# A change to a kernel

A Trainium2 kernel in raw Bass. Each change is traced through the code before it is run; then its result is given, and at the end why.

## The inputs

From the reference program:

~~~python
D_MODEL = 1024
BATCH = 1
SEQ = 512
DEPTH = 2
GRID_W = 64
CTX_LEN = 256
N_MIXERS = 4
MIX_DIFF, MIX_GMLP, MIX_NATTEN, MIX_FOURIER = 0, 1, 2, 3
CTX_READERS = (MIX_DIFF, MIX_NATTEN)
EPS = 1e-6
NEG_INF = -1e30
ROPE_BASE = 10000.0
DA_HEADS = 8
DA_HEAD_DIM = 64
DA_V_DIM = 2 * DA_HEAD_DIM
DA_WIDTH = DA_HEADS * DA_V_DIM
DA_Q_BLOCK = 128
GM_CHUNK = 128
GM_GROUPS = 8
GM_WIDTH = 2 * D_MODEL
GM_GROUP_DIM = GM_WIDTH // GM_GROUPS
NA_HEADS = 16
NA_HEAD_DIM = D_MODEL // NA_HEADS
NA_WIDTH = NA_HEADS * NA_HEAD_DIM
NA_WIN_R = 8
NA_WIN_C = 16
NA_COL_BLOCK = 16
NA_COL_BAND = 2 * NA_COL_BLOCK
FN_GROUPS = 4
N_EXPERTS = 16
EXPERT_DIM = D_MODEL
EC_CAPACITY_FACTOR = 2
kernel_name = 'hybrid_diffusion_trunk'
_drawn_inputs = setup_inputs
def setup_inputs(seed: int = 0) -> dict:
    key = jax.random.key(seed)
    keys = iter(jax.random.split(key, 40))
    def nrm(shape, scale):
        return jax.random.normal(next(keys), shape, jnp.float32) * scale
    def gain(shape):
        return 1.0 + nrm(shape, 0.02)
    n_a, n_b, n_c, n_d = [len(range(kind, DEPTH, N_MIXERS)) for kind in range(N_MIXERS)]
    d = D_MODEL
    return {
        'x': nrm((BATCH, SEQ, d), 1.0),
        'c': nrm((BATCH, d), 1.0),
        'ctx': nrm((BATCH, CTX_LEN, d), 1.0),
        'c_ctx': nrm((d,), 1.0),
        'ada_w': nrm((DEPTH, d, 6 * d), 0.5 * d ** -0.5),
        'ada_b': nrm((DEPTH, 6 * d), 0.01),
        'mixer_norm_g': gain((DEPTH, d)),
        'moe_norm_g': gain((DEPTH, d)),
        'router_w': nrm((DEPTH, d, N_EXPERTS), d ** -0.5),
        'moe_w_gate': nrm((DEPTH, N_EXPERTS, d, EXPERT_DIM), d ** -0.5),
        'moe_w_up': nrm((DEPTH, N_EXPERTS, d, EXPERT_DIM), d ** -0.5),
        'moe_w_down': nrm((DEPTH, N_EXPERTS, EXPERT_DIM, d), EXPERT_DIM ** -0.5),
        'da_w_in': nrm((n_a, d, 3 * DA_WIDTH), d ** -0.5),
        'da_lambda_q1': nrm((n_a, DA_HEAD_DIM), 0.1),
        'da_lambda_k1': nrm((n_a, DA_HEAD_DIM), 0.1),
        'da_lambda_q2': nrm((n_a, DA_HEAD_DIM), 0.1),
        'da_lambda_k2': nrm((n_a, DA_HEAD_DIM), 0.1),
        'da_subln_g': gain((n_a, DA_V_DIM)),
        'da_w_out': nrm((n_a, DA_WIDTH, d), DA_WIDTH ** -0.5),
        'gm_w_in': nrm((n_b, d, 2 * GM_WIDTH), d ** -0.5),
        'gm_v_g': gain((n_b, GM_WIDTH)),
        'gm_w_s': nrm((n_b, GM_GROUPS, GM_CHUNK, GM_CHUNK), GM_CHUNK ** -0.5),
        'gm_b_s': 1.0 + nrm((n_b, GM_GROUPS, GM_CHUNK), 0.02),
        'gm_w_out': nrm((n_b, GM_WIDTH, d), GM_WIDTH ** -0.5),
        'na_w_in': nrm((n_c, d, 3 * NA_WIDTH), d ** -0.5),
        'na_rpb': nrm((n_c, NA_HEADS, 2 * NA_WIN_R - 1, 2 * NA_WIN_C - 1), 0.1),
        'na_w_out': nrm((n_c, NA_WIDTH, d), NA_WIDTH ** -0.5),
        'fn_w_out': nrm((n_d, d, d), d ** -0.5),
        'final_norm_g': gain((d,)),
    }
def setup_inputs(seed=0):
    import zlib
    import numpy as np
    out = dict(_drawn_inputs(seed))
    spreads = {}
    factors = {'ada_b': 3.028,
     'mixer_norm_g': 6.823,
     'moe_norm_g': 6.159,
     'da_lambda_q1': 6.556,
     'da_lambda_k1': 8.0,
     'da_lambda_q2': 6.363,
     'da_lambda_k2': 8.0,
     'da_subln_g': 8.0,
     'gm_v_g': 8.0,
     'gm_b_s': 8.0,
     'final_norm_g': 2.719}
    for name, (base, spread) in spreads.items():
        noise = np.random.default_rng([zlib.crc32(name.encode()), seed]).standard_normal(out[name].shape)
        drawn = base * np.exp(spread * noise) if base else spread * noise
        out[name] = jnp.asarray(drawn.astype(out[name].dtype))
    for name, factor in factors.items():
        out[name] = (out[name] * factor).astype(out[name].dtype)
    return out
~~~

## The kernel

This version passes the check below. Parts that the changes do not touch are left out, as marked.

~~~python
from contextlib import ExitStack
import numpy as np
import concourse.bass as bass
from concourse import mybir
F32 = mybir.dt.float32
F32R = mybir.dt.float32r
BF16 = mybir.dt.bfloat16
I32 = mybir.dt.int32
ALU = mybir.AluOpType
ACT = mybir.ActivationFunctionType
AX = mybir.AxisListType
P = 128
D = 1024
DT = D // P
SEQ = 512
TT = SEQ // P
CTX = 256
CT = CTX // P
KEYS = CTX + SEQ
KT = KEYS // P
GRID_W = 64
EPS = 1e-6
HEADS = 8
HD = 64
# ... lines 25 to 27 left out
GROUPS = 8
NE = 16
CAP = 64
KB = 1024
R_C, R_CC, R_MIX, R_MOE, R_FIN, R_SUB, R_VG, R_N = 0, 8, 16, 32, 48, 56, 57, 73
# ... lines 33 to 36 left out
    rows, cols = (t // GRID_W).astype(np.float32), (t % GRID_W).astype(np.float32)
# ... lines 38 to 46 left out
    ident = np.eye(P, dtype=np.float32)
    tri = np.triu(np.ones((P, P), np.float32))
    slots = np.broadcast_to(np.arange(1, CAP + 1, dtype=np.float32), (P, CAP))
    select = np.tile(np.eye(32, dtype=np.float32), (4, 1))
    return np.ascontiguousarray(np.concatenate([cos, sin, ident, tri, slots, select], axis=1))
def build(nc, ctx, t, out):
    base = 16512
    def at(name, kb, shape, dt=F32):
        return nc.alloc_sbuf_tensor_at(name, shape, dt, offset=base + int(kb * KB))
    cursor = [16 * KB]
    def small(name, shape, dt=F32):
        a = nc.alloc_sbuf_tensor_at(name, shape, dt, offset=base + cursor[0])
        size = int(np.prod(shape[1:])) * (2 if dt == BF16 else 4)
        cursor[0] += (size + 31) // 32 * 32
        assert cursor[0] <= 26 * KB
        return a
    def sem(name):
# ... lines 64 to 70 stand in the diff
    tri = small("tri", [P, P], BF16)
    ones_b = small("ones_b", [P, P], BF16)
    CT1 = small("CT1", [P, R_N])
    CT2 = small("CT2", [P, 96])
    silu_c = small("silu_c", [P, DT, 32])
    MOD = small("MOD", [P, 2, 48])
    MODC = small("MODC", [P, 16])
    coef = small("coef", [P, 5, DT])
# ... lines 79 to 86 left out
    ny = small("ny", [P, HEADS * TT])
# ... lines 88 to 93 left out
    AFF = small("AFF", [P, TT, NE])
    PM = small("PM", [P, TT, NE])
    MB = small("MB", [P, TT, NE], BF16)
    LG = small("LG", [P, TT, NE])
# ... lines 98 to 102 left out
    CXT = at("CXT", 82, [P, DT, CTX])
    SQ0 = at("SQ0", 90, [P, DT, SEQ])
    SQC = at("SQC", 111, [P, DT, CTX])
    DGC = at("DGC", 119, [P, CT, P])
# ... lines 107 to 112 stand in the diff
    H0h = at("H0h", 122, [P, DT, KEYS], F32R)
    H0l = at("H0l", 146, [P, DT, KEYS], F32R)
    RA, RW_ = 8, 3
    rawa = [at(f"rawa_{i}", 26 + 4 * i, [P, 1024]) for i in range(RA)]
# ... lines 117 to 119 left out
    QF = at("QF", 58, [P, HEADS, SEQ])
    KF = at("KF", 74, [P, HEADS, KEYS])
    VF = at("VF", 98, [P, KT, D])
    COS = at("COS", 198, [P, SEQ])
    SIN = at("SIN", 200, [P, SEQ])
    QT = at("QT", 202, [P, KEYS])
    RT = at("RT", 205, [P, SEQ])
    ADS = small("ADS", [P, SEQ])
# ... lines 128 to 132 left out
    E = [at(f"E{i}", 162 + 6 * i, [P, 2, KEYS]) for i in range(4)]
    OSQ = [at(f"OSQ{i}", 156 + 0.5 * i, [P, P]) for i in range(2)]
    VB = [at(f"VB{i}", (46, 157)[i], [P, KT, P]) for i in range(2)]
    OF = at("OF", 26, [P, HEADS, SEQ])
    DGA = [at("DGA0", 42, [P, TT, P]), at("DGA1", 44, [P, TT, P])]
# ... lines 138 to 142 left out
    WR = 6
    ring = [at(f"ring_{i}", 26 + 16 * i, [P, 4, D]) for i in range(WR)]
    XTM = at("XTM", 122, [P, TT, D])
    ACC = at("ACC", 154, [P, DT, SEQ])
# ... lines 147 to 152 stand in the diff
    M8 = at("M8", 204, [NE, 8])
    XS = at("XS", 170, [P, DT, P])
    OH = at("OH", 178, [P, TT, P])
# ... lines 156 to 159 left out
    YS = at("YS", 188, [P, D])
    YH = at("YH", 192, [P, D], F32R)
    YL = at("YL", 196, [P, D], F32R)
# ... lines 163 to 172 stand in the diff
    stgh = [at(f"stgh_{i}", 106 + 8 * i, [P, 2, 512], F32R) for i in range(2)]
# ... lines 174 to 180 left out
    GT = at("GT", 204, [P, 512])
# ... lines 182 to 187 stand in the diff
    SCP = [sc_a, sc_b]
    PB = [bank[0][:, :], bank[1][:, :]] + [s[:, 512 * i:512 * i + 512] for s in SCP for i in range(3)]
# ... lines 190 to 193 left out
    s_const = sem("constants_ready")
# ... lines 195 to 197 left out
    s_xtT = sem("stream_blocks_transposed")
    s_xtc = sem("stream_blocks_copied")
    s_aland = [sem(f"ada_landed_{i}") for i in range(RA)]
    s_wland = [sem(f"w_landed_{i}") for i in range(RW_)]
    s_ada = sem("ada_piece_used")
    s_ads = sem("ada_sums_copied")
    s_adt = sem("ada_sums_transposed")
    s_mod = sem("modulation_ready")
    s_coef = sem("norm_coefficients_ready")
# ... lines 207 to 213 stand in the diff
        def __getitem__(self, name):
            return self.sems[name]
# ... lines 216 to 222 stand in the diff
    s_evq = sem("q_sums_copied")
    s_evk = sem("k_sums_copied")
    s_evv = sem("v_sums_copied")
# ... lines 226 to 238 left out
        def link(self, ins):
            ins.then_inc(self.s, 1)
            self.n = self.n + 1
            self.eng.wait_ge(self.s, self.n)
    HEAD_PIECES = 16
    STEP = []
    for n, extra in enumerate((3, 3, 3, 3, 4, 0)):
        STEP.append(("w", n // 2, n % 2))
        done = sum(kind == "a" for kind, _, _ in STEP)
# ... lines 248 to 251 left out
        src = t[name] if len(t[name].shape) == 1 else t[name].rearrange("a n -> (a n)")
        rows = src.rearrange("(r p) -> r p", p=P)
# ... lines 254 to 262 left out
    def three(out_, wh, wl, xh, xl, first, last, **kw):
# ... lines 264 to 277 stand in the diff
        mm.then_inc(done, 1)
    def rsqrt(ch, sums, n, scale):
        v, y, a = nv[:, 0:n], ny[:, 0:n], na[:, 0:n]
        ch.link(nc.vector.tensor_scalar(v, sums, scale, EPS, ALU.mult, ALU.add))
        ch.link(nc.vector.tensor_scalar(y.bitcast(I32), v.bitcast(I32), 1, None, ALU.logical_shift_right))
        ch.link(nc.vector.tensor_scalar(y.bitcast(I32), y.bitcast(I32), -1.0, float(0x5F3759DF), ALU.mult, ALU.add))
        for _ in range(3):
# ... lines 285 to 293 stand in the diff
            if ready is not None:
                act.wait_ge(ready[0], ready[1](d))
            nc.scalar.activation(sq[:, d, 0:tokens], src[:, d, 0:tokens], ACT.Square).then_inc(N["squares"], 1)
# ... lines 297 to 311 stand in the diff
                    if kind == "w":
                        k = step * 6 + m * 2 + half
                        sp.wait_ge(s_lo, body * 12 + (k + 1))
                        src = t["da_w_in"][0, half * 512:half * 512 + 512, :].rearrange("(a p) n -> p a n", p=P)
                        sp.dma_start(raww[k % RW_][:, :, :], src[:, :, bass.ds(body * 512 + (m * D + step * 256), 256)]
                                     ).then_inc(s_wland[k % RW_], 16)
                    else:
                        k = step * 16 + m
                        sp.wait_ge(s_ada, body * 32 + (HEAD_PIECES + k - RA + 1))
                        kt, c0 = m // 2, (step + 1) * 2048 + m % 2 * 1024
# ... lines 322 to 344 stand in the diff
        pe.wait_ge(s_xload, 16)
        for n in range(12):
            if n == 8:
                pe.wait_ge(s_cload, 16)
            if n >= 4:
                pe.wait_ge(s_xtc, n - 3)
            for j in range(4):
                c = (n - 8) * 2 + j // 2
# ... lines 353 to 370 stand in the diff
    def pe_projections(pe):
        with pe.Fori(0, 2) as body:
            for step in range(2):
                for kind, m, half in STEP:
                    if kind == "a":
# ... lines 376 to 382 stand in the diff
                    pe.wait_ge(s_lo, body * 12 + (RW_ + k + 1))
                    for j in range(4):
                        kt, first, last = half * 4 + j, half == 0 and j == 0, half == 1 and j == 3
                        if m == 0:
                            pe.wait_ge(*nx("lo", kt + 1))
# ... lines 388 to 403 left out
                        else:
                            for i in range(KT):
                                if first and i == 0:
                                    pe.wait_ge(s_evv, body * 6 + (step * 3 + 1))
                                if first and i in (2, 4):
                                    pe.wait_ge(s_evq, body * 4 + (step * 2 + i // 2))
                                c = slice(i * P, i * P + P)
                                mm = three(PB[(6, 0, 1)[i // 2]][:, i % 2 * 256:i % 2 * 256 + 256], H0h[:, kt, c],
                                           H0l[:, kt, c], wh[:, j, :], wl[:, j, :], first and i % 2 == 0, last,
# ... lines 413 to 422 stand in the diff
        act.wait_ge(s_rowT, 1)
# ... lines 424 to 430 stand in the diff
        act.wait_ge(s_lamr, 1)
        nc.scalar.activation(lam_s[:, 2:4], lam_s[:, 0:2], ACT.Exp).then_inc(s_lam, 1)
        act_squares(act, nx, XT, SQ0, SEQ, (s_xtc, lambda d: d + 1))
        act_squares(act, nc_, CXT, SQC, CTX, (s_xtc, lambda d: 9 + d // 2))
        act.wait_ge(s_ada, 16)
        nc.scalar.activation(ADS[:, :], PB[7], ACT.Copy).then_inc(s_ads, 1)
        for N, u, c0 in ((nx, U0, CTX), (nc_, UC0, 0)):
# ... lines 438 to 440 left out
    def act_projections(act):
# ... lines 442 to 452 left out
        with act.Fori(0, 2) as body:
            for step in range(2):
# ... lines 455 to 459 left out
                for j in range(3, 6):
                    hi(body, k + j)
                for h in range(2):
# ... lines 463 to 470 stand in the diff
        ch.link(nc.vector.scalar_tensor_tensor(coef[:, n, :], scale_cols, 1.0, gain_cols, ALU.add, ALU.mult))
# ... lines 472 to 478 stand in the diff
            dve.wait_ge(s_xtT, n + 1)
            dst = XT[:, n, :] if n < 8 else CXT[:, 2 * (n - 8):2 * (n - 8) + 2, :].rearrange("p a n -> p (a n)")
            nc.vector.tensor_copy(dst, PB[n % 4]).then_inc(s_xtc, 1)
        dve.wait_ge(s_lam, 1)
        ch.link(nc.vector.scalar_tensor_tensor(neg_lam[:, :], lam_s[:, 3:4], -LAM_INIT, lam_s[:, 2:3], ALU.add,
# ... lines 484 to 503 stand in the diff
        dve.wait_ge(s_mod, 1)
        dve.wait_ge(s_unit, 2 * DT)
        for N, u, n, c0, B in ((nx, U0, 0, CTX, MOD[:, 0, :]), (nc_, UC0, 1, 0, MODC[:, :])):
            for d in range(DT + 1):
                if d < DT:
                    nc.vector.tensor_scalar(u[:, d, :], u[:, d, :], coef[:, n, d:d + 1], B[:, d:d + 1], ALU.mult,
                                            ALU.add).then_inc(N["scaled"], 1)
# ... lines 511 to 515 left out
    def dve_projections(dve):
        with dve.Fori(0, 2) as body:
            for step in range(2):
                for r in range(4):
# ... lines 520 to 535 left out
                    nc.vector.tensor_tensor(dst, dst, RT[:, :], ALU.add).then_inc(s_rope, 1)
                dve.wait_ge(s_pw, body * 12 + (step * 6 + 8))
                for i, b in enumerate((6, 0, 1)):
                    dst = VF[:, 2 * i:2 * i + 2, bass.ds(body * 512 + step * 256, 256)]
                    nc.vector.tensor_scalar(dst, PB[b].rearrange("p (a n) -> p a n", a=2), 1.0, None, ALU.mult).then_inc(
                        s_evv, 1)
# ... lines 542 to 548 stand in the diff
        nc.gpsimd.memset(ones_b[:, 0:32], 1.0).then_inc(s_lo, RW_)
        nc.gpsimd.memset(ones_b[:, 32:64], 1.0).then_inc(s_pw, 2)
        nc.gpsimd.memset(ones_b[:, 64:96], 1.0).then_inc(s_evv, 3)
# ... lines 552 to 573 left out
    s_zero = sem("q_zeros_written")
# ... lines 575 to 584 left out
    s_at = sem("transposes_copied")
# ... lines 586 to 592 stand in the diff
    SLOTS = HEADS * TT
# ... lines 594 to 612 left out
        return not isinstance(base, int) or (base + h) * TT + qt >= late
# ... lines 614 to 620 stand in the diff
# ... lines 621 to 650 left out
            if due(base, h, qt, 3):
# ... lines 652 to 654 left out
                for kt in range(KT):
                    mm = nc.tensor.matmul(PB[1][:, PV0:PV0 + P], v[:, kt, :], AT[(qt - 3) % 2][:, kt, :],
                                          start=(kt == 0), stop=(kt == KT - 1), skip_group_check=True)
                mm.then_inc(s_pv, 1)
        over_heads(pe, slot)
# ... lines 660 to 666 stand in the diff
# ... lines 667 to 669 left out
                src = PB[0].rearrange("p (a n) -> p a n", a=4)
                nc.scalar.activation(AT[qt % 2][:, 0:4, :], src, ACT.Copy).then_inc(s_at, 1)
# ... lines 672 to 694 left out
    def dve_split_hi(head, b, parts):
        q = QF[:, head, :].rearrange("p a n -> p (a n)")
        k = KF[:, head, :].rearrange("p a n -> p (a n)")
        steps = ((Qh[b][0:HD, 0, :], q[0:HD, :]), (Qh[b][HD:P, 1, :], q[HD:P, :]), (Kh[b][:, :], k))
        for n in parts:
            nc.vector.tensor_scalar(*steps[n], 1.0, None, ALU.mult).then_inc(s_qkh, 1)
    def dve_attention(dve):
        dve.wait_ge(s_rope, 1 + 16)
        dve.wait_ge(s_pw, PROJ_PW)
        for i in range(2):
# ... lines 705 to 714 stand in the diff
# ... lines 715 to 723 left out
            if due(base, h, qt, 1):
# ... lines 725 to 736 left out
                nc.vector.scalar_tensor_tensor(e[:, 0, :], e[:, 1, :], row_ratio[:, par, 1:2], e[:, 0, :], ALU.mult,
                                               ALU.add).then_inc(s_comb, 1)
            if qt < 3 and due(base, h, qt, -TT):
                need(dve, s_qkl, base * 3 + 3 * h)
                dve_split_hi(bass.ds(base + (h + 1), 1), 1 - h, (qt,))
# ... lines 742 to 751 stand in the diff
            k = KF[:, head, :].rearrange("p a n -> p (a n)")
            for n, (dst, src, hi) in enumerate(((Ql[b][0:HD, 0, :], q[0:HD, :], Qh[b][0:HD, 0, :]),
# ... lines 754 to 758 left out
                nc.gpsimd.tensor_tensor(dst, src, hi, ALU.subtract).then_inc(s_qkl, 1)
            pool.wait_ge(s_qkl, count + 3)
        def v_of_head(b, columns, count):
# ... lines 762 to 768 stand in the diff
            for h in range(2):
                lo(bass.ds(body * 2 + h, 1), body * 6 + 3 * h, h)
# ... lines 771 to 774 left out
    s_olo = sem("w_out_lo_ready")
    s_opw = sem("w_out_piece_used")
# ... lines 777 to 880 left out
    PAIRS = NE // 2
    PIECES = 12
    class Signals:
# ... lines 884 to 897 left out
        landed = [sem(f"ring_landed_{i}") for i in range(WR)]
# ... lines 899 to 902 left out
        def __call__(self, name, n, slot=None):
            if name == "land":
                return self.landed[slot], n + self.layer * (PAIRS * PIECES // WR * 16)
            return self.sems[name], n + self.layer * self.KINDS[name][1]
    ME = [Signals(0), Signals(1)]
    RING = [[ring[(i + 2) % WR] for i in range(WR)], ring]
    def over_pairs(eng, pair):
        pair(0, True, False)
# ... lines 911 to 917 stand in the diff
            src = t[name][L, bass.ds(i * 2 + r // 6, 1), r % 2 * 512:r % 2 * 512 + 512, :]
            sp.dma_start(RING[L][r % WR][:, :, :], src.rearrange("e (a p) n -> p (e a) n", p=P)).then_inc(
                S["land"][r % WR], 16)
# ... lines 921 to 926 stand in the diff
        with sp.Fori(1, PAIRS) as i:
            for r in range(PIECES):
                sp.wait_ge(*S("used", i * PIECES + (r - WR + 1)))
                load(i, r)
    FREE = [(4, 5, 6, 7, 0, 1, 2, 3), (0, 1, 2, 3, 4, 5, 6, 7)]
# ... lines 932 to 937 stand in the diff
        for d in range(DT):
# ... lines 939 to 941 left out
            pe.wait_ge(*N("squares", d + 1))
            mm = nc.tensor.matmul(PB[F[0]][h:h + 32, :], ones[:, 0:32], SQ[:, d, :], start=(d < 4), stop=(d >= 4))
        mm.then_inc(S["parts"], 1)
        small = PB[F[5]]
# ... lines 946 to 967 left out
        for i in range(TT):
            mm = nc.tensor.transpose(PB[F[6]][0:NE, i * P:i * P + P], AFF[:, i, :], ident[:, :])
# ... lines 970 to 978 stand in the diff
            for j in range(i + 1):
                mm = nc.tensor.matmul(PB[F[5]][:, i * NE:i * NE + NE], tri[:, :] if j == i else ones_b[:, :],
                                      MB[:, j, :], start=(i == 0), stop=(j == i), skip_group_check=True)
        mm.then_inc(S["rank"], 1)
# ... lines 983 to 988 stand in the diff
                mm = nc.tensor.matmul(PB[4 + d // 4][:, d % 4 * P:d % 4 * P + P], XTM[:, j, d * P:d * P + P],
                                      OH[:, j, :], start=(d % 4 == 0 and j == 0), stop=(j == TT - 1),
                                      skip_group_check=True)
# ... lines 992 to 1006 left out
        S = ME[L]
# ... lines 1008 to 1063 left out
    def act_moe_head(act, L, N, added):
        S, F = ME[L], FREE[L]
# ... lines 1066 to 1068 left out
        def tokens(n):
            act.wait_ge(*S("hb", n + 1))
            i, half = n % TT, n // TT * 512
            nc.scalar.activation(XTM[:, i, half:half + 512], PB[F[BLOCK[n % 4]]], ACT.Copy,
                                 scale=ny[:, i:i + 1]).then_inc(S["tm"], 1)
# ... lines 1074 to 1076 left out
        tokens(0)
        act.wait_ge(*S("afft", 1))
# ... lines 1079 to 1084 stand in the diff
        act.wait_ge(*S("gath", count))
        for d in range(4):
            ins = nc.scalar.activation(XS[:, d, :], PB[4][:, d * P:d * P + P], ACT.Identity,
                                       bias=MOD[:, L, 24 + d:25 + d], scale=coef[:, 2 + 2 * L, d:d + 1])
        ins.then_inc(S["xsa"], 1)
    def act_moe(act, L):
        S = ME[L]
# ... lines 1092 to 1133 left out
        S = ME[L]
# ... lines 1135 to 1146 left out
    def dve_moe_head(dve, ch, L, N, added):
        S, F = ME[L], FREE[L]
        dve.wait_ge(*S("parts", 1))
        nc.vector.tensor_copy(SUMC[:, :], PB[F[0]]).then_inc(S["pc0"], 1)
        sums = PB[F[5]]
# ... lines 1152 to 1167 left out
        for i in range(TT):
            ins = nc.vector.tensor_scalar(AFF[:, i, :], LG[:, i, :], st4[:, 0, i:i + 1], None, ALU.mult)
        ins.then_inc(S["aff"], 1)
        dve.wait_ge(*S("wk", 1))
        for n in range(CAP // 8):
            ch.link(nc.vector.max(M8[:, :], WK[:, :]))
# ... lines 1174 to 1180 stand in the diff
        ch.link(nc.vector.tensor_tensor(PM[:, :, :], PB[F[5]][:, 0:TT * NE].rearrange("p (a n) -> p a n", a=TT),
                                        MB[:, :, :], ALU.mult))
# ... lines 1183 to 1188 stand in the diff
        for d in range(4, DT):
            ins = nc.vector.tensor_scalar(XS[:, d, :], PB[5][:, (d - 4) * P:(d - 3) * P], coef[:, 2 + 2 * L, d:d + 1],
                                          MOD[:, L, 24 + d:25 + d], ALU.mult, ALU.add)
        ins.then_inc(S["xsb"], 1)
    def dve_moe(dve, L):
        S = ME[L]
# ... lines 1195 to 1200 left out
                nc.vector.tensor_tensor(ACC[:, d, :], PB[6 + d % 2], ACC[:, d, :], ALU.add).then_inc(S["acc"], 1)
# ... lines 1202 to 1238 left out
    s_wc = sem("spatial_weights_copied")
# ... lines 1240 to 1247 left out
    def sp_gmlp(sp):
# ... lines 1249 to 1254 left out
        for n in range(V_PIECES + U_PIECES + O_PIECES):
# ... lines 1256 to 1260 left out
            else:
                m = n - V_PIECES - U_PIECES
                src = t["gm_w_out"][0, m % 8 * 256:m % 8 * 256 + 256, m // 8 * 512:m // 8 * 512 + 512]
            sp.dma_start(rawg[n % RAWG][:, :, :], src.rearrange("(a p) n -> p a n", p=P)).then_inc(
                s_gland[n % RAWG], 16)
    def pool_gmlp(pool):
        for n in range(V_PIECES + U_PIECES + O_PIECES):
            pool.wait_ge(s_ghi, n + 1)
# ... lines 1269 to 1284 stand in the diff
                        kt = 2 * n + j
                        pe.wait_ge(*ng("lo", kt + 1))
# ... lines 1287 to 1337 left out
    def act_gmlp(act):
# ... lines 1339 to 1344 left out
        for d in range(DT):
            act.wait_ge(*ng("scaled", d + 1))
# ... lines 1347 to 1353 stand in the diff
            act.wait_ge(s_gused, 4 * c + 4)
            v = V1[:, 4 * c:4 * c + 4, i, :]
            src = PB[4 * (c % 2) + i].rearrange("p (a n) -> p a n", a=4)
            nc.scalar.activation(v, src, ACT.Gelu_apprx_tanh).then_inc(s_gel, 1)
# ... lines 1358 to 1366 left out
        for n in range(2, V_PIECES + U_PIECES + O_PIECES):
# ... lines 1368 to 1373 left out
                    u_tile(c - 4, i)
# ... lines 1375 to 1388 stand in the diff
                nc.vector.scalar_tensor_tensor(H1l[:, d - 1, :], U1[:, d - 1, :], MOD[:, 1, d - 1:d],
                                               H1h[:, d - 1, :], ALU.add, ALU.subtract).then_inc(ng["lo"], 1)
# ... lines 1391 to 1414 left out
        for d in range(DT):
            if d % 4 == 0:
# ... lines 1417 to 1424 stand in the diff
    s_fo = sem("final_second_halves_ready")
# ... lines 1426 to 1434 stand in the diff
            nc.scalar.activation(FO[:, n // 2, 512:1024], PB[n], ACT.Copy, scale=ny[:, n // 2:n // 2 + 1]).then_inc(
                s_fo, 1)
    def dve_final(dve, ch):
        for d in range(DT):
# ... lines 1439 to 1445 stand in the diff
            dve.wait_ge(s_ft, n + 1)
# ... lines 1447 to 1458 stand in the diff
                pe.wait_ge(s_fny, 1)
# ... lines 1460 to 1469 left out
    def before_experts_0(sp):
        def before(r):
            if r == 0:
                sp.wait_ge(s_qkl, 3 * HEADS)
                sp.wait_ge(s_vb, HEADS)
            elif r == 4:
                sp_out_projection(sp, (7,))
                sp.wait_ge(s_ohl, HEADS)
            elif r == 5:
                sp.wait_ge(s_osp, HEADS)
                sp.wait_ge(s_olo, 2)
        return before
    def before_experts_1(sp):
        def before(r):
            if r == 0:
                sp.wait_ge(s_gused, V_PIECES + U_PIECES)
            elif r == 2:
                sp.wait_ge(s_sv, GW // P)
            elif r == 4:
                sp.wait_ge(s_gl, GW // P)
            elif r == 5:
                sp.wait_ge(s_gused, V_PIECES + U_PIECES + O_PIECES)
        return before
    block = ctx.enter_context(nc.Block())
    @block.sync
# ... lines 1495 to 1503 stand in the diff
        pe_head(pe)
# ... lines 1505 to 1527 left out
        ch = Chain(dve, s_dve)
# ... lines 1529 to 1566 left out
~~~

## The check

Each version is built for the chip and then run in the instruction-level simulator with its race detector on. The run must end, and the outputs must be finite and agree with the reference within bounds. A version can fail by a data race, a semaphore race, a deadlock, NaN or inf, wrong values, a read of memory that it has not written, or a refusal by the build. The simulator fills memory that was never written with NaN and refuses most reads of bytes that still belong to an earlier tile. The race detector takes semaphore waits and drains, with what follows from them, as order. Queue order serves between TensorE's matmuls and transposes, except in the row-tile case below; on another engine it does not order a compute instruction's write after an earlier compute instruction's read, whatever the distance. It also counts as data races, when nothing orders them, two engines on one PSUM bank and 32-partition quadrant, reads included; two matmuls from different row tiles of one tiling mode into one bank and quadrant; and two Pool instructions in which different Q7 cores both read or both write the same 16 partitions, the cores being counted from each operand's start partition. A wait on an engine's compute instruction covers its earlier compute instructions. Most reads of SBUF or PSUM bytes last written under another tensor's name are refused, padding included.

## Change 1, to the kernel above

~~~diff
--- before.py
+++ after.py
@@ -64,7 +64,6 @@
         return ctx.enter_context(nc.semaphore(name))
     XT = at("XT", 0, [P, DT, SEQ])
     ident = small("ident", [P, P])
-    ident_r = small("ident_r", [P, P], F32R)
     ones = small("ones", [P, P])
     slots = small("slots", [P, CAP])
     select = small("select", [P, 32])
@@ -107,6 +106,8 @@
     ROWS1 = at("ROWS1", 106, [R_N, P])
     ROWS2 = at("ROWS2", 107, [96, P])
     TRI0 = at("TRI0", 108, [P, P])
+    ROWX = at("ROWX", 202, [P, SEQ])
+    ROWC = at("ROWC", 204, [P, CTX])
     U0 = at("U0", 58, [P, DT, SEQ])
     UC0 = at("UC0", 74, [P, DT, CTX])
     DG0 = at("DG0", 109, [P, TT, P])
@@ -147,6 +148,7 @@
     SQ = at("SQ", 170, [P, DT, SEQ])
     SUMC = at("SUMC", 186, [P, SEQ])
     LOGC = at("LOGC", 188, [P, SEQ])
+    adap = [at(f"adap_{i}", (190, 194, 138, 142, 146, 150)[i], [P, 1024]) for i in range(6)]
     rw_pad = at("rw_pad", 206, [P, DT, 32])
     WK = at("WK", 200, [NE, SEQ])
     MKT = at("MKT", 202, [NE, SEQ])
@@ -163,10 +165,11 @@
     H1h = at("H1h", 26, [P, DT, SEQ], F32R)
     H1l = at("H1l", 42, [P, DT, SEQ], F32R)
     U1 = at("U1", 58, [P, DT, SEQ])
-    SQ1 = at("SQ1", 74, [P, DT, SEQ])
+    SQ1 = at("SQ1", 78, [P, DT, SEQ])
     DG1 = at("DG1", 94, [P, TT, P])
+    ROWG = at("ROWG", 96, [P, SEQ])
     RW1 = at("RW1", 58, [P, TT, D])
-    WSR = at("WSR", 90, [P, GROUPS, P])
+    WSR = at("WSR", 74, [P, GROUPS, P])
     UT = at("UT", 90, [P, 4, SEQ])
     WST = at("WST", 98, [P, GROUPS, P])
     BSB = at("BSB", 102, [P, GROUPS, P])
@@ -182,6 +185,7 @@
     FG = at("FG", 26, [P, DT, SEQ])
     FO = at("FO", 42, [P, TT, D])
     FSQ = at("FSQ", 58, [P, DT, SEQ])
+    ROWF = at("ROWF", 74, [P, SEQ])
     bank = [ctx.enter_context(nc.psum_tensor(f"bank{i}", [P, 512], F32)) for i in range(2)]
     sc_a = ctx.enter_context(nc.psum_tensor("sc_a", [P, 1536], F32))
     sc_b = ctx.enter_context(nc.psum_tensor("sc_b", [P, 1536], F32))
@@ -207,7 +211,7 @@
     s_dve = sem("vector_chain")
     s_act = sem("scalar_chain")
     class Norm:
-        TOTAL = dict(squares=DT, sums=1, diag=1, spread=1, scaled=DT, hi=DT, lo=DT)
+        TOTAL = dict(squares=DT, parts=1, copied=1, sums=1, diag=1, spread=1, scaled=DT, hi=DT, lo=DT)
         sems = {k: sem(f"norm_{k}") for k in TOTAL}
         def __init__(self, before, applied_before):
             self.before, self.applied_before = before, applied_before
@@ -216,7 +220,7 @@
         def __call__(self, name, n):
             summed = name in ("squares", "sums")
             return self.sems[name], n + self.TOTAL[name] * (self.before if summed else self.applied_before)
-    nx, nc_, nm0, ng, nm1 = Norm(0, 0), Norm(1, 1), Norm(2, 2), Norm(3, 2), Norm(4, 3)
+    nx, nc_, nm0, ng, nm1, nf = Norm(0, 0), Norm(1, 1), Norm(2, 2), Norm(3, 2), Norm(4, 3), Norm(5, 3)
     s_hi = sem("w_hi_ready")
     s_lo = sem("w_lo_ready")
     s_pw = sem("w_piece_used")
@@ -264,14 +268,22 @@
         nc.tensor.matmul(out_, wh, xh, start=first, stop=False, **kw)
         nc.tensor.matmul(out_, wh, xl, start=False, stop=False, **kw)
         return nc.tensor.matmul(out_, wl, xh, start=False, stop=last, **kw)
-    def pe_sums(pe, N, sq, acc, tokens):
-        n = tokens // P
+    def pe_sums(pe, N, sq, rows):
         for d in range(DT):
             pe.wait_ge(*N("squares", d + 1))
-            for i in range(n):
-                mm = nc.tensor.matmul(acc[:, i:i + 1], sq[:, d, i * P:(i + 1) * P], ones[:, 0:1],
-                                      start=(d == 0 and i == 0), stop=(d == DT - 1), skip_group_check=True)
+            g = d % 4 * 32
+            mm = nc.tensor.matmul(rows[g:g + 32, 0:sq.shape[2]], ones[:, 0:32], sq[:, d, :], start=(d < 4),
+                                  stop=(d >= 4))
+        mm.then_inc(N["parts"], 1)
+    def pe_sums_by_token(pe, N, rows, out_):
+        pe.wait_ge(*N("copied", 1))
+        for i in range(rows.shape[1] // P):
+            mm = nc.tensor.matmul(out_[:, i:i + 1], rows[:, i * P:i * P + P], select[:, 0:1], start=True, stop=True,
+                                  skip_group_check=True)
         mm.then_inc(N["sums"], 1)
+    def dve_copy_sums(dve, N, bank_, rows):
+        dve.wait_ge(*N("parts", 1))
+        nc.vector.tensor_copy(rows[:, :], bank_[:, 0:rows.shape[1]]).then_inc(N["copied"], 1)
     def pe_spread(pe, done, dg, acc, n):
         for i in range(n):
             mm = nc.tensor.matmul(acc[:, i * P:(i + 1) * P], ones[:, :], dg[:, i, :], start=True, stop=True)
@@ -285,9 +297,10 @@
             ch.link(nc.vector.tensor_tensor(a, y, y, ALU.mult))
             ch.link(nc.vector.scalar_tensor_tensor(a, a, -0.5, v, ALU.mult, ALU.mult))
             ch.link(nc.vector.scalar_tensor_tensor(y, a, 1.5, y, ALU.add, ALU.mult))
-    def diagonal(dg, n, done):
+    def diagonal(dg, n, done, first=0):
         for i in range(n):
-            ins = nc.vector.tensor_scalar(dg[:, i, :], ident[:, :], ny[:, i:i + 1], None, ALU.mult)
+            y = ny[:, first + i:first + i + 1]
+            ins = nc.vector.tensor_scalar(dg[:, i, :], ident[:, :], y, None, ALU.mult)
         ins.then_inc(done, 1)
     def act_squares(act, N, src, sq, tokens, ready=None):
         for d in range(DT):
@@ -297,15 +310,13 @@
     def sp_projections(sp):
         sp.dma_start(XR[:, :, :], t["x"][0].rearrange("(a p) n -> p a n", p=P)).then_inc(s_xload, 16)
         sp.dma_start(CR[:, :, :], t["ctx"][0].rearrange("(a p) n -> p a n", p=P)).then_inc(s_cload, 16)
-        def first_sweep(layer, m, used):
-            if m + used >= RA:
-                sp.wait_ge(s_ada, m + used - RA + 1)
-            c0 = m % 2 * 1024
-            sp.dma_start(rawa[m % RA][:, :], t["ada_w"][layer, m // 2 * P:m // 2 * P + P, c0:c0 + 1024]).then_inc(
-                s_aland[m % RA], 16)
         sp.wait_ge(s_cload, 16)
         for m in range(16):
-            first_sweep(0, m, 0)
+            if m >= RA:
+                sp.wait_ge(s_ada, m - RA + 1)
+            c0 = m % 2 * 1024
+            sp.dma_start(rawa[m % RA][:, :], t["ada_w"][0, m // 2 * P:m // 2 * P + P, c0:c0 + 1024]).then_inc(
+                s_aland[m % RA], 16)
         with sp.Fori(0, 2) as body:
             for step in range(2):
                 for kind, m, half in STEP:
@@ -322,23 +333,21 @@
                         src = t["ada_w"][bass.ds(body, 1), kt * P:(kt + 1) * P, c0:c0 + 1024]
                         sp.dma_start(rawa[k % RA][:, :], src.rearrange("a p n -> p (a n)")).then_inc(
                             s_aland[k % RA], 16)
-        for m in range(16):
-            first_sweep(1, m, HEAD_PIECES + 64)
-    def pe_ada(pe, k, m, landed):
+    def pe_ada(pe, piece, m, landed, bank_=PB[7]):
         pe.wait_ge(*landed)
         for j in range(2):
             g = 2 * (m % 2) + j
-            mm = nc.tensor.matmul(PB[7][32 * g:32 * g + 32, :], silu_c[:, m // 2, :], rawa[k % RA][:, 512 * j:512 * j + 512],
+            mm = nc.tensor.matmul(bank_[32 * g:32 * g + 32, :], silu_c[:, m // 2, :], piece[:, 512 * j:512 * j + 512],
                                   start=(m < 2), stop=(m >= 14))
         mm.then_inc(s_ada, 1)
-    def pe_ada_columns(pe, n):
+    def pe_ada_columns(pe, n, bank_=PB[7]):
         pe.wait_ge(s_ads, n + 1)
         for b in range(4):
-            mm = nc.tensor.transpose(PB[7][:, b * P:(b + 1) * P], ADS[:, b * P:(b + 1) * P], ident[:, :])
+            mm = nc.tensor.transpose(bank_[:, b * P:(b + 1) * P], ADS[:, b * P:(b + 1) * P], ident[:, :])
         mm.then_inc(s_adt, 1)
     def pe_head(pe):
         pe.wait_ge(s_small, SMALL)
-        pe.wait_ge(s_const, 4)
+        pe.wait_ge(s_const, 3)
         nc.tensor.transpose(PB[0][:, 0:R_N], ROWS1[:, :], ident[0:R_N, 0:R_N]).then_inc(s_rowT, 1)
         nc.tensor.transpose(PB[1][:, 0:96], ROWS2[:, :], ident[0:96, 0:96]).then_inc(s_rowT, 1)
         pe.wait_ge(s_ct, 2)
@@ -353,18 +362,17 @@
                 src = XR[:, j, n * P:(n + 1) * P] if n < 8 else CR[:, j % 2, c * P:c * P + P]
                 mm = nc.tensor.transpose(PB[n % 4][:, j * P:(j + 1) * P], src, ident[:, :])
             mm.then_inc(s_xtT, 1)
+        pe_sums(pe, nx, SQ0, PB[5])
+        pe_sums(pe, nc_, SQC, PB[6])
         pe.wait_ge(s_silu, 2)
         for n in range(16):
-            pe_ada(pe, n, n, (s_aland[n % RA], (n // RA + 1) * 16))
+            pe_ada(pe, rawa[n % RA], n, (s_aland[n % RA], (n // RA + 1) * 16))
+            if n == 0:
+                pe_sums_by_token(pe, nx, ROWX, PB[4])
+                pe_sums_by_token(pe, nc_, ROWC, PB[4][:, TT:])
             if n == 3:
-                pe.wait_ge(s_xtc, 12)
-                pe_sums(pe, nx, SQ0, PB[1], SEQ)
-            if n == 5:
-                pe_sums(pe, nc_, SQC, PB[2], CTX)
-            if n == 7:
                 pe.wait_ge(*nx("diag", 1))
                 pe_spread(pe, nx["spread"], DG0, PB[0], TT)
-            if n == 9:
                 pe.wait_ge(*nc_("diag", 1))
                 pe_spread(pe, nc_["spread"], DGC, PB[3], CT)
         pe_ada_columns(pe, 0)
@@ -376,7 +384,7 @@
                         k = step * 16 + m
                         if m == 0:
                             pe.wait_ge(s_mod, body * 2 + (step + 1))
-                        pe_ada(pe, k, m, (s_aland[k % RA], body * 64 + (HEAD_PIECES // RA + k // RA + 1) * 16))
+                        pe_ada(pe, rawa[k % RA], m, (s_aland[k % RA], body * 64 + (HEAD_PIECES // RA + k // RA + 1) * 16))
                         continue
                     k = step * 6 + m * 2 + half
                     wh, wl = st0h[k % 2], st0l[k % 2]
@@ -413,10 +421,6 @@
                                            skip_group_check=True)
                     mm.then_inc(s_pw, 1)
                 pe_ada_columns(pe, body * 2 + (step + 1))
-        pe.wait_ge(s_mod, 5)
-        for m in range(16):
-            pe_ada(pe, m, m, (s_aland[m % RA], ((HEAD_PIECES + 64 + m) // RA + 1) * 16))
-        pe_ada_columns(pe, 5)
     def act_head(act):
         for dst, src in SMALL_LOADS:
             act.dma_start(dst, src).then_inc(s_small, 16)
@@ -424,7 +428,7 @@
         nc.scalar.activation(CT1[:, :], PB[0][:, 0:R_N], ACT.Copy).then_inc(s_ct, 1)
         act.wait_ge(s_rowT, 2)
         nc.scalar.activation(CT2[:, :], PB[1][:, 0:96], ACT.Copy).then_inc(s_ct, 1)
-        act.wait_ge(s_const, 4)
+        act.wait_ge(s_const, 3)
         act.wait_ge(s_ct, 1)
         for r in range(2):
             nc.scalar.activation(silu_c[:, :, r], CT1[:, 8 * r:8 * r + 8], ACT.Silu).then_inc(s_silu, 1)
@@ -463,8 +467,8 @@
                     copy_sums(body, k + 3, step * 4 + 2 + h, (2 + 2 * h, 3 + 2 * h), 384, s_evk)
                 act.wait_ge(s_ada, body * 32 + (HEAD_PIECES + 16 * (step + 1)))
                 nc.scalar.activation(ADS[:, :], PB[7], ACT.Copy).then_inc(s_ads, 1)
-    def dve_modulation(dve, n, dst, r, bias):
-        src = PB[7].rearrange("p (b g r) -> p g b r", b=4, g=4)[:, :, :, r]
+    def dve_modulation(dst, r, bias, bank_=PB[7]):
+        src = bank_.rearrange("p (b g r) -> p g b r", b=4, g=4)[:, :, :, r]
         return nc.vector.tensor_tensor(dst.rearrange("p (g b) -> p g b", g=4), src,
                                        bias.rearrange("p (g b) -> p g b", g=4), ALU.add)
     def dve_coef(ch, n, scale_cols, gain_cols):
@@ -472,7 +476,6 @@
     def dve_head(dve, ch):
         dve.wait_ge(s_small, SMALL)
         nc.vector.tensor_copy(tri[:, :], TRI0[:, :]).then_inc(s_const, 1)
-        nc.vector.tensor_copy(ident_r[:, :], ident[:, :]).then_inc(s_const, 1)
         ch.link(nc.vector.tensor_tensor(lam4[:, 0:4:2, :], lam4[:, 0:4:2, :], lam4[:, 1:4:2, :], ALU.mult))
         nc.vector.tensor_reduce(lam_s[:, 0:2], lam4[:, 0:4:2, :], AX.X, ALU.add).then_inc(s_lamr, 1)
         for n in range(12):
@@ -484,20 +487,19 @@
                                                ALU.subtract))
         dve.wait_ge(s_ct, 2)
         ch.link(nc.vector.tensor_scalar(subg[:, :], CT1[:, R_SUB:R_SUB + 1], SUB_SCALE, None, ALU.mult))
-        dve.wait_ge(*nx("sums", 1))
-        rsqrt(ch, PB[1][:, 0:TT], TT, 1.0 / D)
+        dve_copy_sums(dve, nx, PB[5], ROWX)
+        dve_copy_sums(dve, nc_, PB[6], ROWC)
+        dve.wait_ge(*nc_("sums", 1))
+        rsqrt(ch, PB[4][:, 0:TT + CT], TT + CT, 1.0 / D)
         diagonal(DG0, TT, nx["diag"])
-        dve.wait_ge(*nc_("sums", 1))
-        dve.wait_ge(*nx("diag", 1))
-        rsqrt(ch, PB[2][:, 0:CT], CT, 1.0 / D)
-        diagonal(DGC, CT, nc_["diag"])
+        diagonal(DGC, CT, nc_["diag"], TT)
         for N, src, u, b in ((nx, XT, U0, 0), (nc_, CXT, UC0, 3)):
             dve.wait_ge(*N("spread", 1))
             for d in range(DT):
                 nc.vector.tensor_tensor(u[:, d, :], src[:, d, :], PB[b][:, 0:u.shape[2]], ALU.mult).then_inc(s_unit, 1)
         dve.wait_ge(s_adt, 1)
-        dve_modulation(dve, 0, MODC[:, :], 1, CT2[:, 0:16])
-        ch.link(dve_modulation(dve, 0, MOD[:, 0, 0:16], 0, CT2[:, 0:16]))
+        dve_modulation(MODC[:, :], 1, CT2[:, 0:16])
+        ch.link(dve_modulation(MOD[:, 0, 0:16], 0, CT2[:, 0:16]))
         dve_coef(ch, 0, MOD[:, 0, 8:16], CT1[:, R_MIX:R_MIX + 8])
         nc.vector.scalar_tensor_tensor(coef[:, 1, :], MODC[:, 8:16], 1.0, CT1[:, R_MIX:R_MIX + 8], ALU.add,
                                        ALU.mult).then_inc(s_mod, 1)
@@ -542,7 +544,7 @@
                 dve.wait_ge(s_adt, body * 2 + (step + 2))
                 c = (step + 1) * 16
                 dst = MOD[:, bass.ds(body, 1), c:c + 16].rearrange("p a n -> p (a n)")
-                dve_modulation(dve, None, dst, 0, CT2[:, bass.ds(body * 48 + c, 16)]).then_inc(s_mod, 1)
+                dve_modulation(dst, 0, CT2[:, bass.ds(body * 48 + c, 16)]).then_inc(s_mod, 1)
     def pool_head(pool):
         nc.gpsimd.memset(ones[:, :], 1.0).then_inc(s_const, 1)
         nc.gpsimd.memset(silu_c[:, :, :], 0.0).then_inc(s_const, 1)
@@ -586,7 +588,7 @@
     s_pv = sem("tile_times_v_ready")
     s_osq = sem("tile_output_copied")
     s_sub = sem("tile_squares_summed")
-    PROJ_ADA = HEAD_PIECES + 64 + 16
+    PROJ_ADA = HEAD_PIECES + 64
     PROJ_PW = 2 + 24
     PV0 = 256
     SUMS0 = 384
@@ -614,7 +616,7 @@
     def pe_attention(pe):
         pe.wait_ge(s_evv, 3 + 12)
         pe.wait_ge(s_evk, 2 + 4 * 2)
-        pe.wait_ge(s_mod, 6)
+        pe.wait_ge(s_mod, 5)
         pe.wait_ge(s_zero, 1)
         def slot(base, h, qt):
             s = base * TT + (TT * h + qt)
@@ -660,7 +662,6 @@
     def act_attention(act):
         act.wait_ge(s_pw, PROJ_PW)
         act.wait_ge(s_ada, PROJ_ADA)
-        nc.scalar.activation(ADS[:, :], PB[7], ACT.Copy).then_inc(s_ads, 1)
         def slot(base, h, qt):
             s = base * TT + (TT * h + qt)
             if due(base, h, qt, 2):
@@ -705,10 +706,9 @@
             for q in (Qh, Ql):
                 nc.vector.memset(q[i][HD:P, 0, :].bitcast(F32), 0.0)
                 ins = nc.vector.memset(q[i][0:HD, 1, :].bitcast(F32), 0.0)
-        ins.then_inc(s_zero, 1)
-        dve_split_hi(slice(0, 1), 0, range(3))
-        dve.wait_ge(s_adt, 6)
-        dve_modulation(dve, 5, MOD[:, 1, 0:16], 0, CT2[:, 48:64]).then_inc(s_mod, 1)
+            ins.then_inc(s_zero, 1)
+            if i == 0:
+                dve_split_hi(slice(0, 1), 0, range(3))
         def slot(base, h, qt):
             s = base * TT + (TT * h + qt)
             par = qt % 2
@@ -742,10 +742,7 @@
         over_heads(dve, slot)
     def pool_attention(pool):
         pool.wait_ge(s_pw, PROJ_PW)
-        pool.wait_ge(s_zero, 1)
         pool.wait_ge(s_rope, 1 + 16)
-        pool.wait_ge(s_evv, 3 + 12)
-        pool.wait_ge(s_ada, PROJ_ADA)
         pool.wait_ge(s_sin, 16)
         def lo(head, count, b):
             q = QF[:, head, :].rearrange("p a n -> p (a n)")
@@ -762,7 +759,10 @@
             nc.gpsimd.tensor_copy(VB[b][:, :, :], VF[:, :, columns]).then_inc(s_vb, 1)
             pool.wait_ge(s_vb, count)
         lo(slice(0, 1), 0, 0)
+        pool.wait_ge(s_evv, 3 + 12)
+        pool.wait_ge(s_ada, PROJ_ADA)
         v_of_head(0, slice(0, P), 1)
+        pool.wait_ge(s_zero, 2)
         lo(slice(1, 2), 3, 1)
         v_of_head(1, slice(P, 2 * P), 2)
         with pool.Fori(1, HEADS // 2) as body:
@@ -911,7 +911,7 @@
         with eng.Fori(1, PAIRS - 1) as i:
             pair(i, False, False)
         pair(PAIRS - 1, False, True)
-    def sp_moe(sp, L, before):
+    def sp_moe(sp, L, before, between):
         S = ME[L]
         def load(i, r):
             name = ("moe_w_gate", "moe_w_up", "moe_w_down")[r % 6 // 2]
@@ -921,6 +921,7 @@
         for r in range(WR):
             before(r)
             load(0, r)
+        between(sp)
         for r in range(WR, PIECES):
             sp.wait_ge(*S("used", r - WR + 1))
             load(0, r)
@@ -932,6 +933,17 @@
     CONST0 = TT * NE
     SUM0 = CONST0 + NE
     BLOCK = (2, 3, 4, 0)
+    def sp_last_sweep(sp):
+        for m in range(16):
+            if m == 0:
+                sp.wait_ge(s_olo, 5)
+            if m == 2:
+                sp.wait_ge(s_opw, 8)
+            if m >= 6:
+                sp.wait_ge(s_ada, PROJ_ADA + m - 5)
+            c0 = m % 2 * 1024
+            sp.dma_start(adap[m % 6][:, :], t["ada_w"][1, m // 2 * P:m // 2 * P + P, c0:c0 + 1024]).then_inc(
+                s_aland[m % 6], 16)
     def pe_moe_head(pe, L, N, added):
         S, F = ME[L], FREE[L]
         pe.wait_ge(*S("rwc", 3))
@@ -970,9 +982,12 @@
         mm.then_inc(S["afft"], 1)
         for n in range(4, 8):
             tokens(n)
+        if L == 0:
+            for m in range(16):
+                pe_ada(pe, adap[m % 6], m, (s_aland[m % 6], (PROJ_ADA // RA + m // 6 + 1) * 16), PB[F[7]])
         pe.wait_ge(*S("mask", 1))
         for i in range(TT):
-            mm = nc.tensor.transpose(PB[F[7]][:, i * NE:i * NE + NE], MKT[:, i * P:i * P + P], ident[0:NE, 0:NE])
+            mm = nc.tensor.transpose(PB[F[6]][:, i * NE:i * NE + NE], MKT[:, i * P:i * P + P], ident[0:NE, 0:NE])
         mm.then_inc(S["maskt"], 1)
         pe.wait_ge(*S("mb", 1))
         for i in range(TT):
@@ -983,6 +998,9 @@
         pe.wait_ge(*S("oh", 1))
         pe.wait_ge(*S("tm", 2 * TT))
         pe_gather(S)
+        if L == 0:
+            pe_ada_columns(pe, 5, PB[F[7]])
+            pe.wait_ge(s_mod, 6)
     def pe_gather(S):
         for d in range(DT):
             for j in range(TT):
@@ -1079,6 +1097,9 @@
         nc.scalar.activation(WK[:, :], PB[F[6]][0:NE, :], ACT.Copy).then_inc(S["wk"], 1)
         for n in range(1, 2 * TT):
             tokens(n)
+        if L == 0:
+            act.wait_ge(s_ada, PROJ_ADA + 16)
+            nc.scalar.activation(ADS[:, :], PB[F[7]], ACT.Copy).then_inc(s_ads, 1)
         act_gathered(act, L, 1)
     def act_gathered(act, L, count):
         S = ME[L]
@@ -1174,7 +1195,7 @@
             ch.link(nc.vector.match_replace(WK[:, :], M8[:, :], WK[:, :], -1.0))
         nc.vector.tensor_scalar(MKT[:, :], WK[:, :], 0.0, None, ALU.is_lt).then_inc(S["mask"], 1)
         dve.wait_ge(*S("maskt", 1))
-        nc.vector.tensor_copy(MB[:, :, :], PB[F[7]][:, 0:TT * NE].rearrange("p (a n) -> p a n", a=TT)).then_inc(
+        nc.vector.tensor_copy(MB[:, :, :], PB[F[6]][:, 0:TT * NE].rearrange("p (a n) -> p a n", a=TT)).then_inc(
             S["mb"], 1)
         dve.wait_ge(*S("mb", 1))
         dve.wait_ge(*S("rank", 1))
@@ -1183,6 +1204,9 @@
         dve_one_hots(S, lambda a: slice(a, a + 1))
         nc.vector.memset(ACC[:, :, :], 0.0).then_inc(S["zero"], 1)
         dve_gathered(dve, L, 1)
+        if L == 0:
+            dve.wait_ge(s_adt, 6)
+            dve_modulation(MOD[:, 1, 0:16], 0, CT2[:, 48:64], PB[F[7]]).then_inc(s_mod, 1)
     def dve_gathered(dve, L, count):
         S = ME[L]
         dve.wait_ge(*S("gath", count))
@@ -1269,16 +1293,18 @@
             nc.gpsimd.tensor_tensor(stgl[n % 2][:, :, :], rawg[n % RAWG][:, :, :], stgh[n % 2][:, :, :],
                                     ALU.subtract).then_inc(s_glo, 1)
     def pe_gmlp(pe):
-        pe_sums(pe, ng, SQ1, PB[0], SEQ)
+        pe_sums(pe, ng, SQ1, PB[0])
+        pe_sums_by_token(pe, ng, ROWG, PB[1])
         pe.wait_ge(*ng("diag", 1))
-        pe_spread(pe, ng["spread"], DG1, PB[1], TT)
+        pe_spread(pe, ng["spread"], DG1, PB[7], TT)
         pe.wait_ge(s_gs, 32)
         for g in range(GROUPS):
-            mm = nc.tensor.transpose(PB[2 + g // 4][:, g % 4 * P:g % 4 * P + P], WSR[:, g, :], ident[:, :])
+            mm = nc.tensor.transpose(PB[5 + g // 4][:, g % 4 * P:g % 4 * P + P], WSR[:, g, :], ident[:, :])
         mm.then_inc(s_ws, 1)
-        pe.wait_ge(s_wc, 2)
         with pe.Fori(0, 2) as body:
             for c in range(2):
+                if c == 1:
+                    pe.wait_ge(s_wc, 2)
                 for n in range(4):
                     pe.wait_ge(s_glo, body * 8 + (c * 4 + n + 1))
                     for j in range(2):
@@ -1347,7 +1373,7 @@
             nc.scalar.activation(H1h[:, d, :], U1[:, d, :], ACT.Identity, bias=MOD[:, 1, d:d + 1]).then_inc(ng["hi"], 1)
         act.wait_ge(s_ws, 1)
         for i in range(2):
-            src = PB[2 + i].rearrange("p (a n) -> p a n", a=4)
+            src = PB[5 + i].rearrange("p (a n) -> p a n", a=4)
             nc.scalar.activation(WST[:, 4 * i:4 * i + 4, :], src, ACT.Copy).then_inc(s_wc, 1)
         def v_tile(c, i):
             n = 4 * c + i
@@ -1375,14 +1401,15 @@
             hi(n)
     def dve_gmlp(dve, ch):
         dve_coef(ch, 3, MOD[:, 1, 8:16], CT1[:, R_MIX + 8:R_MIX + 16])
+        dve_copy_sums(dve, ng, PB[0], ROWG)
         dve.wait_ge(*ng("sums", 1))
-        rsqrt(ch, PB[0][:, 0:TT], TT, 1.0 / D)
+        rsqrt(ch, PB[1][:, 0:TT], TT, 1.0 / D)
         diagonal(DG1, TT, ng["diag"])
         dve.wait_ge(*ng("spread", 1))
         dve.wait_ge(*ME[0]("add", DT))
         for d in range(DT + 1):
             if d < DT:
-                nc.vector.scalar_tensor_tensor(U1[:, d, :], XT[:, d, :], coef[:, 3, d:d + 1], PB[1], ALU.mult,
+                nc.vector.scalar_tensor_tensor(U1[:, d, :], XT[:, d, :], coef[:, 3, d:d + 1], PB[7], ALU.mult,
                                                ALU.mult).then_inc(ng["scaled"], 1)
             if d > 0:
                 dve.wait_ge(*ng("hi", d))
@@ -1417,8 +1444,6 @@
                 dve.wait_ge(s_gused, V_PIECES + U_PIECES + 8 * (d // 4 + 1))
             nc.vector.scalar_tensor_tensor(XT[:, d, :], PB[d], MOD[:, 1, 16 + d:17 + d], XT[:, d, :], ALU.mult,
                                            ALU.add).then_inc(s_xg, 1)
-    s_fsq = sem("final_squares_ready")
-    s_fsum = sem("final_squares_summed")
     s_fg = sem("stream_times_gain_ready")
     s_fny = sem("final_factors_ready")
     s_ft = sem("final_blocks_turned")
@@ -1426,9 +1451,7 @@
     s_fo2 = sem("final_first_halves_ready")
     s_out = sem("output_written")
     def act_final(act):
-        for d in range(DT):
-            act.wait_ge(*ME[1]("add", d + 1))
-            nc.scalar.activation(FSQ[:, d, :], XT[:, d, :], ACT.Square).then_inc(s_fsq, 1)
+        act_squares(act, nf, XT, FSQ, SEQ, (ME[0]["add"], lambda d: DT + d + 1))
         act.wait_ge(s_fny, 1)
         for n in range(1, 2 * TT, 2):
             act.wait_ge(s_ft, n + 1)
@@ -1439,7 +1462,8 @@
             dve.wait_ge(*ME[1]("add", d + 1))
             nc.vector.tensor_scalar(FG[:, d, :], XT[:, d, :], CT1[:, R_FIN + d:R_FIN + d + 1], None, ALU.mult).then_inc(
                 s_fg, 1)
-        dve.wait_ge(s_fsum, 1)
+        dve_copy_sums(dve, nf, PB[0], ROWF)
+        dve.wait_ge(*nf("sums", 1))
         rsqrt(ch, PB[1][:, 0:TT], TT, 1.0 / D)
         nc.vector.tensor_copy(st4[:, 0, :], ny[:, 0:TT]).then_inc(s_fny, 1)
         for n in range(0, 2 * TT, 2):
@@ -1447,12 +1471,8 @@
             nc.vector.tensor_scalar(FO[:, n // 2, 0:512], PB[n], ny[:, n // 2:n // 2 + 1], None, ALU.mult).then_inc(
                 s_fo2, 1)
     def pe_final(pe):
-        for d in range(DT):
-            pe.wait_ge(s_fsq, d + 1)
-            for i in range(TT):
-                mm = nc.tensor.matmul(PB[1][:, i:i + 1], FSQ[:, d, i * P:i * P + P], ones[:, 0:1],
-                                      start=(d == 0 and i == 0), stop=(d == DT - 1), skip_group_check=True)
-        mm.then_inc(s_fsum, 1)
+        pe_sums(pe, nf, FSQ, PB[0])
+        pe_sums_by_token(pe, nf, ROWF, PB[1])
         pe.wait_ge(s_fg, DT)
         for n in range(2 * TT):
             if n == 1:
@@ -1495,9 +1515,9 @@
     def _(sp):
         sp_projections(sp)
         sp_out_projection(sp, range(7))
-        sp_moe(sp, 0, before_experts_0(sp))
+        sp_moe(sp, 0, before_experts_0(sp), sp_last_sweep)
         sp_gmlp(sp)
-        sp_moe(sp, 1, before_experts_1(sp))
+        sp_moe(sp, 1, before_experts_1(sp), lambda sp: None)
         sp_final(sp)
     @block.tensor
     def _(pe):
~~~

### Trace

1. Hunks in order.
- `ident_r` and its copy go; `s_const` waits drop from 4 to 3.
- New SBUF: `ROWX` 202-204, `ROWC` 204-205, `ROWG` 96-98, `ROWF` 74-76, six 4 KiB `adap` at 190, 194, 138, 142, 146, 150. `SQ1` moves to 78-94, `WSR` to 74-78.
- `Norm` gains `parts`, `copied`, and `nf = Norm(5, 3)`.
- `pe_sums` now makes row sums in four quadrants; `dve_copy_sums` and `pe_sums_by_token` finish. Head banks 5, 6, 4; one rsqrt over 6 columns.
- The sixth ada sweep leaves projections/attention for the layer 0 MoE head (`sp_last_sweep`, bank `F[7]`); the mask transposes move to `F[6]`.
- Attention: `s_zero` counts 2, Pool waits are reordered, `s_mod` 6 becomes 5, and `PROJ_ADA` becomes 80.
- gMLP: banks 0, 1, 7, 5, 6; the `s_wc` wait moves to `c == 1`. The final norm uses `nf`.

2. `s_const`. Increments: `tri` copy 1, `ones` 1, `silu_c` 1, total 3. The old total with `ident_r` was 4. Both printed waits are 3 and still cover every producer. Any unprinted use of `ident_r` cannot be judged.

3. Are the row sums right? For d=0..3 `start=True` at partitions 0, 32, 64, 96; for d=4..7 the same quadrant accumulates with `stop=True`. The Trainium skill's PSUM page says a first matmul clears bits per bank and quadrant, so the four groups are independent. All have K=128, so one row tile. Each quadrant holds 32 equal rows. `select[:, 0:1]` is 1 at partitions 0, 32, 64, 96 only, so the second matmul adds the four partial sums once. All 128 partitions are written before the copy. Values correct.

4. Do `parts` and `copied` count correctly, since `summed` names only `squares` and `sums`? They use `applied_before`. Increments come from nx, nc_, ng, nf only, as the MoE head uses `S["parts"]`. Waits: nx 1, nc_ 2, ng 1+2=3, nf 1+3=4. They match. `sums`: nf waits 1+5=6; ng's wait of 4 in the passing code requires the MoE head to add one, so nm1 gives 5 and nf 6. `squares`: nf waits 40+d+1, after five norms of 8. Closed.

5. Head order. PE finishes 12 transposes, then waits squares. ACT squares need `s_xtc`, which DVE supplies before its own `parts` wait; the lam exp precedes the squares on ACT. PE then runs ada n=0, waits `copied` 1 and 2, writes bank 4 columns 0-3 and 4-5. DVE waits `nc_("sums")`=2, reads `PB[4][:, 0:6]`; each `start=True` clears bits, not data. At n=3 PE waits both diags. No cycle. `diagonal(DGC, CT, ..., TT)` reads `ny` 4 and 5, which is the ctx pair. Banks 0 and 3 had been read by DVE copies earlier than the diag increments.

6. `ROWX`/`ROWC` overlay `QT` (202-205). Could QT be written early? Its users follow projection pieces, and PE starts these after the sums; DVE itself waited on `sums`. Closed. The places of `XR` and `CR` are left out.

7. Projection and attention counts. `s_mod`: 1 in the head, 4 in the loop, 5 at attention; PE waits 5, so bank 7 has been read. `s_ada`: 16+64=80. `s_ads` and `s_adt` are at 5.

8. `s_zero`. DVE: i=0 memsets, inc to 1, split head 0; i=1 memsets, inc to 2. Does Pool's first `lo` run too early without `s_zero`? It subtracts the hi parts, which DVE writes after the first increment, and its `Ql[0]` halves are disjoint from the zero halves. The `s_qkh` wait is in left-out lines 754-758. Does PE read `Ql[1]` zeros with only `s_zero` 1? Pool waits `s_zero` 2 before `lo(slice(1, 2), 3, 1)`, whose `s_qkl` count of 6 marks head 1 as ready; PE's wait for it is left out. `VB0` at 46 lies over `rawa`; `s_ada` 80 still stands before `v_of_head(0, ...)`. The places of Ql and Kl are left out.

9. Last sweep semaphores. Each `s_aland` has had 80/8=10 uses. m=0: wait (10+0+1)*16=176; m=6: 192; m=12 on slot 0: 208; m=15 on slot 3: 208. SP for m=6 waits `s_ada` 81, i.e. piece 0 used; for m=15 waits 90, piece 9 used, the same slot 3. No two loads of one slot fly together.

10. Deadlock through SP? SP stands in `between` before ring piece 6. PE's MoE head takes no ring piece before the gather, so ada m can run. `s_opw` 8 needs out-projection piece 7, loaded in `before(4)`. ACT finishes all tokens, then waits `s_ada` 96 and copies ADS; PE waits `s_ads` 6 only after gather; DVE gives the mask and one-hots in between, finishes gathered, waits `s_adt` 6, and gives `s_mod` 6. Each wait has an earlier producer.

11. adap bytes. `LOGC` ends at 190, `XTM` at 138, and `ACC` begins at 154, so only `YS`/`YH`/`YL` (188-200) overlap in print; they are written after experts on PE, behind the sweep. Earlier owners are guarded by `s_olo` 5 and `s_opw` 8; the out-projection buffers are left out, so these two numbers cannot be checked fully.

12. Bank 3 (`F[7]`, layer 0). PE has waited for all 8 squares of XT, hence the adds that read the out-projection banks. Tokens use banks 6, 7, 0, 4; gather uses 4, 5. ACT reads bank 3 at `s_ada` 96; PE's transposes wait `s_ads` 6; PE goes on only after `s_mod` 6. Bank `F[6]`: ACT's WK copy precedes `mask` through DVE, so the PE rewrite is ordered; DVE reads it before `mb`. `MOD[:, 1, 0:16]` is next read after DVE waits on later PE work, which follows PE's `s_mod` wait.

13. gMLP. `SQ1` now spans ring_3 and ring_4; ACT writes it after `add`, which follows every read of pair 7. `WSR` moves from ring_4 (layer 0 slot 2, piece 8) to ring_3 (slot 1, piece 7). Could its DMA come too early? `BSB` at 102 is still in ring_4, so the unprinted wait must cover piece 8, and `used` is in PE order. `UT` overlaps `SQ1`, `DG1` and `ROWG`, but follows later PE pieces.

14. gMLP banks. c=0 writes banks 0-3: bank 0 was read before `copied`, bank 1 before `diag`. c=1 writes 4-7: banks 5, 6 are covered by `s_wc` 2; bank 7's last read by DVE precedes `ng("lo", 8)`, which PE waits at n=3, j=1 of c=0. ACT's WST copies need only `s_ws`, issued before the loop.

15. Final. `ME[0]["add"]` with DT+d+1 is the layer 1 count, as the names share semaphores. Bank 0 is read before `copied`; bank 1 is guarded by `s_fny` at n=1. `ROWF` is in ring_3 after all expert reads.

16. No fault is found. The riskiest new access is the DMA into `adap_0` and `adap_1` beside the out-projection, closed by `sp.wait_ge(s_olo, 5)` as far as printed. In bank 3, `pe.wait_ge(s_mod, 6)` closes the reuse. The forecast is a pass, with doubt left for unprinted placements.

Verdict before the run: it passes the check (chance of passing: 82 in 100).

### Result

The version passed the check.

## Why change 1 passed

A near version failed with a data race:

~~~text
PsumBankConflict: PSUM bank conflict (core 0): PE WRITE(bank1) and the earlier DVE READ(bank1) both use PSUM bank 1, partitions 0-31, and nothing orders them: the earlier instruction is DVE instruction #14 and engine PE is only synchronized with DVE instructions through #12.
Prior Instruction I-7259 : DVE TensorCopy wait:S[stream_blocks_transposed]>=10 out=[dt.float32@CXT_87_set+512:[[2048, 128], [1, 512]]] in=[dt.float32@bank1_set:[[512, 128], [1, 512]]]  update:S[stream_blocks_copied]++1
[cut]
~~~

From that version to this one (the hunks that bear on the fault; 4 others are left out):

~~~diff
--- before.py
+++ after.py
@@ -364,6 +363,6 @@
                 mm = nc.tensor.transpose(PB[n % 4][:, j * P:(j + 1) * P], src, ident[:, :])
             mm.then_inc(s_xtT, 1)
-        pe_sums(pe, nx, SQ0, PB[1])
-        pe_sums(pe, nc_, SQC, PB[2])
+        pe_sums(pe, nx, SQ0, PB[5])
+        pe_sums(pe, nc_, SQC, PB[6])
         pe.wait_ge(s_silu, 2)
         for n in range(16):
@@ -490,6 +488,6 @@
         dve.wait_ge(s_ct, 2)
         ch.link(nc.vector.tensor_scalar(subg[:, :], CT1[:, R_SUB:R_SUB + 1], SUB_SCALE, None, ALU.mult))
-        dve_copy_sums(dve, nx, PB[1], ROWX)
-        dve_copy_sums(dve, nc_, PB[2], ROWC)
+        dve_copy_sums(dve, nx, PB[5], ROWX)
+        dve_copy_sums(dve, nc_, PB[6], ROWC)
         dve.wait_ge(*nc_("sums", 1))
         rsqrt(ch, PB[4][:, 0:TT + CT], TT + CT, 1.0 / D)
~~~

The change removes the old `pe.wait_ge(s_xtc, 12)` before the head's sums. In the transpose loop PE waits `s_xtc` up to n - 3 = 8 at n = 11, which covers DVE copies n = 0 to 7. ACT's first nx squares ask for no more. Copies n = 8 to 11 of `PB[n % 4]` may still be reading banks 0 to 3 when PE starts the sums.

The near version summed into `PB[1]`. The message's DVE read waits for `stream_blocks_transposed` >= 10, so it is copy n = 9, in bank 1. With tri, `ident_r`, the lambda product and the reduce as #1 to #4, it is #14. The last covered copy, n = 7, is #12, as reported. `PB[2]` likely had the same gap against n = 10 (not run).

Here `pe_sums(pe, nx, SQ0, PB[5])` and `pe_sums(pe, nc_, SQC, PB[6])` use banks the transposes never touch. Banks 0 and 3 come back only after `pe.wait_ge(*nx("diag", 1))` and its `nc_` twin, on DVE work later than all twelve copies. Dropping `ident_r` has no part in this.

The deciding rule is the check's: two engines on one bank and quadrant must be ordered. The PSUM page says that such accesses at the same time raise `PSUM_COLLISION` on hardware.

The trace in hindsight. The forecast was right. Step 5 decided it only in part: it puts the by-token sums in bank 4 and orders banks 0 and 3 through the diags, while banks 5 and 6 are named only in step 1. It never mentions the removed `s_xtc` 12 wait, or that PE holds only 8 copies when the sums begin.

Step 11 is false in "only `YS`/`YH`/`YL` (188-200) overlap in print": `H0h` (122-146) and `H0l` (146-170) also cover the `adap` buffers at 138-154. The other recounted semaphore values hold.

Steps 2, 6, 8, 11 and 13 leaned on left-out lines, and step 10's `s_opw` reading on left-out PE code. The pass settles, for the simulator, the doubts about `s_olo` 5, `s_opw` 8, the zeros and the `WSR` load.

To carry over. When a wait before a PSUM write is removed, count which reads of that bank PE's remaining waits cover, including the last trips of a rotating copy loop, and check that the new bank lies outside that rotation or that PE's waits cover the last reads of it.
